# A change to a kernel

A Trainium2 kernel in Tile. Each change is traced through the code before it is run; then its result is given, and at the end why.

## The inputs

From the reference program:

~~~python
D_MODEL = 1024
BATCH = 1
SEQ = 256
DEPTH = 2
MEM_LEN = 256
HEAD_DIM = 64
EPS = 1e-6
A_WIDTH = D_MODEL // 2
A_HEADS = A_WIDTH // HEAD_DIM
MOBA_BLOCK = 256
MOBA_TOPK = 3
MOBA_QCHUNK = 64
B_HEADS = 4
B_VW = D_MODEL // 4
B_DV = B_VW // B_HEADS
B_DK = B_DV // 2
B_KW = B_HEADS * B_DK
GATE_RANK = 16
GATE_TEMP = 16.0
GLA_CHUNK = 64
M_WIDTH = D_MODEL // 4
M_HEADS = 4
M_DH = M_WIDTH // M_HEADS
IN_SPLITS = (A_WIDTH, A_WIDTH, A_WIDTH, A_WIDTH,
             B_KW, B_KW, B_VW, B_VW, GATE_RANK,
             M_WIDTH, M_WIDTH)
IN_PROJ = sum(IN_SPLITS)
kernel_name = "hymba_moba_gla_mem_hybrid"
_drawn_inputs = setup_inputs
def setup_inputs(seed: int = 0) -> dict:
    key = jax.random.key(seed)
    ks = jax.random.split(key, 16)
    f32 = jnp.float32
    def gain(k, shape):
        return 1.0 + 0.02 * jax.random.normal(k, shape, f32)
    return {
        "x": jax.random.normal(ks[0], (BATCH, SEQ, D_MODEL), f32),
        "mem": jax.random.normal(ks[1], (BATCH, MEM_LEN, D_MODEL), f32),
        "g_pre": gain(ks[2], (DEPTH, D_MODEL)),
        "w_in": jax.random.normal(ks[3], (DEPTH, D_MODEL, IN_PROJ), f32) * D_MODEL ** -0.5,
        "g_q_moba": gain(ks[4], (DEPTH, HEAD_DIM)),
        "g_k_moba": gain(ks[5], (DEPTH, HEAD_DIM)),
        "w_gate_up": jax.random.normal(ks[6], (DEPTH, GATE_RANK, B_KW), f32) * GATE_RANK ** -0.5,
        "b_gate_up": 0.1 * jax.random.normal(ks[7], (DEPTH, B_KW), f32),
        "g_gla_out": gain(ks[8], (DEPTH, B_DV)),
        "g_mem": gain(ks[9], (DEPTH, D_MODEL)),
        "w_mem_kv": jax.random.normal(ks[10], (DEPTH, D_MODEL, 2 * M_WIDTH), f32) * D_MODEL ** -0.5,
        "g_q_mem": gain(ks[11], (DEPTH, M_DH)),
        "g_k_mem": gain(ks[12], (DEPTH, M_DH)),
        "w_out": jax.random.normal(ks[13], (DEPTH, D_MODEL, D_MODEL), f32) * (D_MODEL * 2 * DEPTH) ** -0.5,
    }
def setup_inputs(seed=0):
    import zlib
    import numpy as np
    out = dict(_drawn_inputs(seed))
    spreads = {}
    factors = {'mem': 2.72,
     'g_pre': 5.843,
     'g_q_moba': 8.0,
     'g_k_moba': 8.0,
     'w_gate_up': 2.781,
     'b_gate_up': 6.282,
     'g_gla_out': 8.0,
     'g_mem': 8.0,
     'g_q_mem': 8.0,
     'g_k_mem': 8.0}
    for name, (base, spread) in spreads.items():
        noise = np.random.default_rng([zlib.crc32(name.encode()), seed]).standard_normal(out[name].shape)
        drawn = base * np.exp(spread * noise) if base else spread * noise
        out[name] = __import__('jax').numpy.asarray(drawn.astype(out[name].dtype))
    for name, factor in factors.items():
        out[name] = (out[name] * factor).astype(out[name].dtype)
    return out
~~~

## The kernel

This version passes the check below. Parts that the changes do not touch are left out, as marked.

~~~python
from contextlib import ExitStack
import numpy as np
import concourse.bass as bass
import concourse.tile as tile
from concourse import bacc, mybir
from concourse._compat import with_exitstack
from concourse.bass_utils import run_bass_kernel_spmd
F32 = mybir.dt.float32
F32R = mybir.dt.float32r
AF = mybir.ActivationFunctionType
ALU = mybir.AluOpType
AX = mybir.AxisListType.X
P = 128
L = 2
KT = 8
T = 256
EPS = 1e-6
NPRM = 23
LEVELS = (32, 16, 8, 4, 2, 1)
GRANULES = ("kq", "qa0", "ka0", "va0", "qm", "qa1", "ka1", "va1", "ga0", "ga1", "gb", "gm")
ORDER = ("qa0", "ka0", "va0", "mk", "mv", "ga0", "qm", "gm", "qa1", "ka1", "va1", "ga1", "gb")
KORD = (6, 7, 0, 1, 2, 3, 4, 5)
SPLIT = 6.5
MEMPRIO = 6
WARM = 5
C_ID = 0
C_MASK = 128
C_DIAG = 128 + 80
C_HEAD = C_DIAG + 32
N_CONST = C_HEAD + 4
class Plan:
    LAT = {"P": 220.0, "V": 190.0, "S": 220.0, "G": 200.0, "D": 2100.0}
    def __init__(self):
        self.free = dict.fromkeys(self.LAT, 0.0)
        self.ready = []
        self.pending = []
        self.count = 0
        self.table = "exp"
    def spawn(self, gen, prio=0):
        self.ready.append(Task(gen, prio))
    def run(self):
# ... lines 42 to 94 left out
    def __init__(self, gen, prio):
        self.gen, self.base, self.prio, self.value = gen, prio, prio, None
class Event:
    def __init__(self, plan):
        self.plan, self.time, self.waiters, self.data = plan, None, [], None
    def set(self, time, data=None):
        self.time, self.data = time, data
        for t in self.waiters:
            t.value = time
            self.plan.ready.append(t)
        self.waiters = []
class Slots:
    def __init__(self, plan, slots):
        self.plan, self.slots, self.waiters = plan, [(0.0, i, s) for i, s in enumerate(slots)], []
    def take(self, n):
        self.slots.sort(key=lambda s: s[:2])
        got, self.slots = self.slots[:n], self.slots[n:]
        return got, max(g[0] for g in got)
    def release(self, got, time):
        self.slots += [(time, g[1], g[2]) for g in got]
        while self.waiters:
            w = min(self.waiters, key=lambda w: -w[0].base)
            if len(self.slots) < w[1]:
                return
            self.waiters.remove(w)
            w[0].value = self.take(w[1])
            self.plan.ready.append(w[0])
@with_exitstack
def trunk(ctx, tc, xT_d, memT_d, wvr_d, win_d, wmkv_d, wout_d, prm_d, wup_d, cst_d, nb_d, out_d):
    nc = tc.nc
    cp = ctx.enter_context(tc.tile_pool(name="cp", bufs=1))
    sp = ctx.enter_context(tc.tile_pool(name="sp", bufs=1))
    psp = ctx.enter_context(tc.tile_pool(name="psp", bufs=1, space=bass.MemoryType.PSUM))
    V, S, G, TE = nc.vector, nc.scalar, nc.gpsimd, nc.tensor
    plan = Plan()
    uid = [0]
    def small(shape, nm):
        uid[0] += 1
        return sp.tile([P] + shape, F32, name="%s_%d" % (nm, uid[0]))
    def big(shape, nm, dt=F32, parts=P):
        return cp.tile([parts] + shape, dt, name=nm)
    def pool(n, make):
        return Slots(plan, [make(i) for i in range(n)])
    def ev():
        return Event(plan)
    xT = big([KT, T], "xT")
# ... lines 141 to 148 left out
    rect = big([4, P], "rect")
    ad = atd.rearrange("p g h t -> p (g h) t")
    R_t = big([T], "R")
    vb_t, mkT_t, mv_t, qmT_t = (big([2, T], n) for n in ("vb", "mkT", "mv", "qmT"))
    rT, z_t, a_t, b_t = big([T], "rT", parts=16), big([T], "z"), big([T], "az"), big([T], "b")
    kf, qf, qbd = big([T], "kf"), big([T], "qf"), big([4, T], "qbd")
    e2, eb, k2 = big([5, 64], "e2"), big([3, 64], "eb"), big([4, 64], "k2")
    el, kx = big([6, T], "el"), big([3, T], "kx")
    acc, tm = big([8, 32], "acc"), big([8, 16], "tm")
    ob = big([2, T], "ob")
    banks = Slots(plan, [psp.tile([P, 512], F32, name="bank%d" % i) for i in range(8)])
    raws = pool(3, lambda i: big([KT * 272], "raw%d" % i))
    hls = [(big([KT * 272], "wh%d" % i, F32R), big([KT * 272], "wl%d" % i, F32R)) for i in range(2)]
    sqp = pool(2, lambda i: big([2, T], "sq%d" % i))
    nhp = pool(2, lambda i: big([2, T], "nh%d" % i))
    qTp = pool(2, lambda i: big([2, T], "qT%d" % i))
    kTp = pool(2, lambda i: big([2, T], "kT%d" % i))
    vap = pool(2, lambda i: big([2, T], "va%d" % i))
    gtp = pool(2, lambda i: big([2, T], "gt%d" % i))
    gap = pool(2, lambda i: big([2, T], "ga%d" % i))
# ... lines 169 to 172 left out
    zlp = pool(2, lambda i: big([4, P], "zl%d" % i))
    def op(eng, cost, after=0.0, prio=None, table=None):
        return ("op", [(eng, cost)], after, prio, table)
    def vcost(n, rate=1.04):
        return 75 + rate * n
    def scost(n, psum=False, ptr=0):
        return (55 if psum else 95) + 0.83 * n + 93 * ptr
    def gcost(n, scalar=False):
        return 245 + 0.83 * n if scalar else 75 + 2.4 * n
    def copy(dst, src, n, psum, after, prio=None, scale=None, alts="SV"):
        costs = {"S": scost(n, psum, 0 if scale is None else 1),
                 "V": vcost(n, 1.04 if psum else 0.52) + (0 if scale is None else 60),
                 "G": gcost(n, True)}
        eng, t = yield ("op", [(e, costs[e]) for e in alts], after, prio, None)
        if eng == "S":
            if scale is None:
                S.activation(dst, src, AF.Copy)
            else:
                S.activation(dst, src, AF.Copy, scale=scale)
        elif eng == "G":
            G.tensor_scalar(dst, src, 1.0 if scale is None else scale, 1.0, op0=ALU.mult, op1=ALU.mult)
        elif scale is None:
            V.tensor_copy(dst, src)
        else:
            V.tensor_scalar(dst, src, scale, None, op0=ALU.mult)
        return t
    def col(l, i, n=1):
        return prm[:, l, i:i + n]
    def sub(t, n):
        return t[:, :KT * n].rearrange("p (k n) -> p k n", n=n)
    seq = []
    for l in range(L):
        for n in ("vr", "kq", *ORDER):
            if n == "mk":
                seq.append((l, "mT", memT_d, T))
            seq.append((l, n, wvr_d[l], 272) if n == "vr" else (l, n, wmkv_d[l, ("mk", "mv").index(n)], T)
                       if n in ("mk", "mv") else (l, n, win_d[l, GRANULES.index(n)], T))
        seq += [(l, "o%d" % g, wout_d[l, g], T) for g in range(4)]
    wts = {(l, n): [ev() for _ in range(4)] for l, n, _, _ in seq}
    worder = [(l, n) for l, n, _, _ in seq if n != "mT"]
# ... lines 213 to 222 left out
    done = {}
    fed = [0]
    def split_x(src, l, g0, hi, lo, k, t, prio):
        t1 = yield from copy(hi[:, k], src[:, k], T, False, t, prio, col(l, g0 + k), "SG")
        t2 = yield op("V", vcost(T) + 60, t1, prio)
        V.scalar_tensor_tensor(lo[:, k], src[:, k], col(l, g0 + k), hi[:, k].bitcast(F32),
                               op0=ALU.mult, op1=ALU.subtract)
        return t2
    def square_into(src, n, sqs, t, first, prio):
        got, t0 = yield ("acq", sqp, 1)
        sq = got[0][2]
# ... lines 234 to 252 left out
        for i, (l, nm, src, n) in enumerate(seq):
# ... lines 254 to 297 left out
    def first_x(c, t):
        for k in (2 * c, 2 * c + 1):
            t1 = yield from split_x(xT, 0, 0, xh, xl, k, t, 9)
            xev[0][k].set(t1)
    def first_sq(t):
        got, t0 = yield ("acq", sqsp, 1)
        for c in range(4):
            t = yield from square_into(xT[:, 2 * c:2 * c + 2], 2, got[0][2], max(t, t0), c == 0, 5)
        sq_ev[0].set(t, got)
    def split(i, l, nm, n, got, ts):
        raw = sub(got[0][2], n)
        wi = worder.index((l, nm))
        hi, lo = (sub(x, n) for x in hls[wi % 2])
        done[l, nm] = (hi, lo)
        for c in range(4):
            cs = slice(2 * c, 2 * c + 2)
            t0 = 0
            if wi >= 2:
                t0 = yield ("wait", wrel[worder[wi - 2]][c])
            prio = 9 if i <= fed[0] + 1 else SPLIT
            td = yield ("wait", ts[c])
            t1 = yield op("S", scost(2 * n), max(t0, td), prio)
            S.activation(hi[:, cs], raw[:, cs], AF.Copy)
            t2 = yield op("V", vcost(2 * n), t1, prio)
            V.tensor_sub(lo[:, cs], raw[:, cs], hi[:, cs].bitcast(F32))
            wts[l, nm][c].set(t2)
        raws.release(got, t2)
    def memsplit(l, got, t):
# ... lines 326 to 331 left out
        else:
            td = yield ("wait", odone[l - 1])
            t = max(t, td)
        for k in range(KT):
            t1 = yield from split_x(raw, l, 8, oh, ol, k, t, MEMPRIO)
            mev[l][k].set(t1)
        raws.release(got, t1)
    def stats(sq, t, out, Rout):
        got, t0 = yield ("acq", banks, 1)
        ps = got[0][2]
        t = yield op("P", 430, max(t, t0), 9)
        for tt in range(2):
# ... lines 344 to 349 left out
        t1 = yield op("G", 700, t, 9)
        G.tensor_tensor(r, v, nhalf[:, 0:2], op=ALU.pow)
        t = yield op("V", 80, t, 9)
        V.tensor_scalar(e, v, EPS, None, op0=ALU.mult)
        out.set(t1, (r, e))
        if Rout is not None:
            got, t0 = yield ("acq", banks, 1)
            tc_ = yield ("wait", cst_ev)
            ps = got[0][2]
            t = yield op("P", 430, max(t1, t0, tc_), 9)
# ... lines 360 to 363 left out
            V.tensor_copy(R_t, ps[:, :T])
            banks.release(got, t)
            Rout.set(t)
    def headnorm(ps3, e, t, after_read, prio=None):
        v = ps3.rearrange("p t (h d) -> p (t h) d", d=64)
        got, t0 = yield ("acq", sqp, 1)
        sq = got[0][2].rearrange("p t (h d) -> p (t h) d", d=64)
        t = yield op("S", scost(512, True), max(t, t0), prio)
        S.activation(sq, v, AF.Square, scale=0.125)
        ss, c = small([8], "ss"), small([8], "cc")
        t = yield op("V", vcost(512), t, prio)
        V.tensor_reduce(ss, sq, axis=AX, op=ALU.add)
        sqp.release(got, t)
        t = yield op("V", 90, t, prio)
        if e is None:
            V.tensor_scalar(ss, ss, EPS, None, op0=ALU.add)
        else:
            s2 = ss.rearrange("p (t h) -> p t h", t=2)
            V.tensor_tensor(s2, s2, e[:, :, None].to_broadcast([P, 2, 4]), op=ALU.add)
        t = yield op("G", 1620, t, prio)
        G.tensor_tensor(c, ss, nhalf, op=ALU.pow)
        got, t0 = yield ("acq", nhp, 1)
        t = yield op("V", vcost(512), max(t, t0), prio)
        V.tensor_tensor(got[0][2].rearrange("p t (h d) -> p (t h) d", d=64), v,
                        c[:, :, None].to_broadcast([P, 8, 64]), op=ALU.mult)
        after_read(t)
        return got, t
    def transposed(nh, t, prio=None):
        n = nh[0][2]
        got, t0 = yield ("acq", banks, 1)
        ps = got[0][2].rearrange("p (m t) -> p m t", m=2)
        tc_ = yield ("wait", cst_ev)
        t = yield op("P", 440, max(t, t0, tc_), prio)
        for m in range(2):
            for tt in range(2):
                TE.transpose(ps[:, m, tt * P:tt * P + P], n[:, tt, m * P:m * P + P], ident)
        nhp.release(nh, t)
        return got, ps, t
    def vr_evac(l, got, t):
        tr = yield ("wait", rs_ev[l])
        rs = rs_ev[l].data[0]
        t = max(t, tr)
        rb = small([2, 16], "rb")
        for tt in range(2):
            t1 = yield op("V", 140, t)
            V.tensor_scalar(rb[:, tt], got[tt][2][:, 256:272], rs[:, tt:tt + 1], None, op0=ALU.mult)
        t2 = 0
        for tt in range(2):
            t2 = yield from copy(vb_t[:, tt], got[tt][2][:, :T], T, True, t, None, rs[:, tt:tt + 1])
        banks.release(got, max(t1, t2))
        got, t0 = yield ("acq", banks, 1)
        tc_ = yield ("wait", cst_ev)
        ps = got[0][2]
        t = yield op("P", 220, max(t0, t1, tc_))
        for tt in range(2):
            TE.transpose(ps[:16, tt * P:tt * P + P], rb[:, tt], ident)
        t = yield op("V", vcost(T), t)
        V.tensor_copy(rT, ps[:16, :T])
        banks.release(got, t)
        got, t0 = yield ("acq", banks, 1)
        ps = got[0][2]
        t = yield op("P", 440, max(t, t0))
        TE.matmul(ps[:, :T], lhsT=wup[:, l], rhs=rT, start=True, stop=True)
        t = yield op("S", scost(T, True, 1), t)
        S.activation(z_t, ps[:, :T], AF.Identity, bias=col(l, 20))
        banks.release(got, t)
        t = yield op("S", scost(T), t)
        S.activation(a_t, z_t, AF.Abs)
        t = yield op("S", scost(T), t, table="exp")
        S.activation(a_t, a_t, AF.Exp, scale=-1.0)
        t = yield op("S", scost(T), t, None, "ln")
        S.activation(a_t, a_t, AF.Ln, bias=1.0)
        t = yield op("V", vcost(T), t)
        V.scalar_tensor_tensor(z_t, z_t, 0.0, a_t, op0=ALU.min, op1=ALU.subtract)
        t = yield op("V", vcost(T), t)
        V.tensor_tensor_scan(b_t, rst, z_t, 0.0, op0=ALU.mult, op1=ALU.add)
        b_ev[l].set(t, max(t1, t2))
    def kq_evac(l, got, t):
        tr = yield ("wait", R_ev[l])
        ps = got[0][2]
        t = max(t, tr)
        t1 = yield op("V", vcost(T), t)
        V.tensor_tensor(kf, ps[:, 0:T], R_t, op=ALU.mult)
        t2 = yield op("V", vcost(T), t)
        V.tensor_tensor(qf, ps[:, T:2 * T], R_t, op=ALU.mult)
        banks.release(got, t2)
        t = t2
        for h in range(4):
            t = yield op("G", gcost(T, True), t2)
            G.tensor_scalar(qbd[:, h], qf, cst[:, C_HEAD + h:C_HEAD + h + 1], 1.0, op0=ALU.mult, op1=ALU.mult)
        tb = yield ("wait", b_ev[l])
        yield from gla(l, t, t1, tb)
    def gla(l, tq, tk, tb):
# ... lines 457 to 468 left out
        t1 = yield op("S", scost(192), tb, table="exp")
        S.activation(eb, bc[:, 1:4], AF.Exp, scale=1.0 / 16)
        t = yield op("S", scost(320), t, table="exp")
        S.activation(e2, e2, AF.Exp, scale=1.0 / 16)
        te = max(t, t1, tq)
# ... lines 474 to 477 left out
        got, t0 = yield ("acq", zlp, 1)
# ... lines 479 to 483 left out
        bk, t0 = yield ("acq", banks, 1)
        t = yield op("P", 860, max(t, t3, t0))
        TE.matmul(bk[0][2], lhsT=k2[:, 0:2], rhs=z7, start=True, stop=True)
# ... lines 487 to 489 left out
        got, t0 = yield ("acq", zlp, 1)
# ... lines 491 to 494 left out
        bk, t0 = yield ("acq", banks, 1)
# ... lines 496 to 499 left out
        zlp.release(got, t)
        t = yield from copy(ad[0:64, :, 64:128], p6[0:64], 512, True, t)
        banks.release(bk, t)
        t = tb
        for i, s in enumerate(LEVELS):
            n = T // (2 * s)
            bv = b.rearrange("p (n t) -> p n t", t=2 * s)
            evw = el[:, i].rearrange("p (n t) -> p n t", t=2 * s)
            ref = bv[:, :, s - 1:s].to_broadcast([P, n, s])
            t = yield op("V", vcost(128), tb)
            V.tensor_tensor(evw[:, :, 0:s], ref, bv[:, :, 0:s], op=ALU.subtract)
            t = yield op("V", vcost(128), tb)
            V.tensor_tensor(evw[:, :, s:2 * s], bv[:, :, s:2 * s], ref, op=ALU.subtract)
        te = [0, 0]
        for c in range(2):
            te[c] = yield op("S", scost(768), t, table="exp")
            S.activation(el[:, 3 * c:3 * c + 3], el[:, 3 * c:3 * c + 3], AF.Exp, scale=1.0 / 16)
        bk, t0 = yield ("acq", banks, 1)
        pd = bk[0][2][:, :256].rearrange("p (g h t) -> p g h t", g=2, h=4)
        t = yield op("P", 860, max(tq, tk, t0))
# ... lines 520 to 524 left out
        V.tensor_tensor(acc, pd.rearrange("p g h t -> p (g h) t"),
                        cst[:, None, C_DIAG:C_DIAG + 32].to_broadcast([P, 8, 32]), op=ALU.mult)
        banks.release(bk, ta)
        tkx = 0
        t32 = 0
        for i, s in enumerate(LEVELS):
            n = T // (2 * s)
            if i % 3 == 0:
                tkx = yield op("V", vcost(768), max(tkx, te[i // 3]))
                V.tensor_tensor(kx, el[:, i:i + 3], kf[:, None, :].to_broadcast([P, 3, T]), op=ALU.mult)
            got, t0 = yield ("acq", zlp, 1)
            z = got[0][2]
            qv = qbd.rearrange("p h (n t) -> p h n t", t=2 * s)
            evw = el[:, i].rearrange("p (n t) -> p n t", t=2 * s)
            tz = yield op("G", gcost(512), max(t0, te[i // 3]))
            G.tensor_tensor(z.rearrange("p h (n t) -> p h n t", t=s), qv[:, :, :, s:2 * s],
                            evw[:, None, :, s:2 * s].to_broadcast([P, 4, n, s]), op=ALU.mult)
            bk, t0 = yield ("acq", banks, 1)
# ... lines 543 to 572 left out
        bk, t0 = yield ("acq", banks, 1)
        po = bk[0][2].rearrange("p (a t) -> p a t", a=2)
# ... lines 575 to 579 left out
            hs = slice(64 * h, 64 * h + 64)
            TE.matmul(po[:, 1, hs], lhsT=rect[:, h], rhs=vb_t[:, 0, hs], start=True, stop=False)
            TE.matmul(po[:, 1, hs], lhsT=atd[:, 1, h], rhs=vb_t[:, 1, hs], start=False, stop=True)
        nh, t = yield from headnorm(po, None, t, lambda tt: banks.release(bk, tt))
        bk2, ps, t = yield from transposed(nh, t)
        tr = yield ("wait", R_ev[l])
        t = yield op("V", vcost(512) + 60, max(t, tr))
        V.scalar_tensor_tensor(ob, ps, col(l, 22), R_t[:, None, :].to_broadcast([P, 2, T]),
                               op0=ALU.mult, op1=ALU.mult)
        banks.release(bk2, t)
        ob_ev[l].set(t)
    ob_ev = [ev() for _ in range(L)]
    def qk_evac(l, nm, got, t, out, scale):
        e_ev = mrs_ev if nm == "mk" else rs_ev[l]
        te = yield ("wait", e_ev)
        ps = got[0][2].rearrange("p (a t) -> p a t", a=2)
        nh, t = yield from headnorm(ps, e_ev.data[1], max(t, te), lambda tt: banks.release(got, tt))
        bk, ps, t = yield from transposed(nh, t)
        if nm in ("mk", "qm"):
            dst, slot, t0 = (mkT_t if nm == "mk" else qmT_t), None, 0
        else:
            slot, t0 = yield ("acq", qTp if nm[0] == "q" else kTp, 1)
            dst = slot[0][2]
        t = yield from copy(dst, ps, 512, True, max(t, t0), None, scale)
        banks.release(bk, t)
        out.set(t, (dst, slot))
    def val_evac(l, nm, got, t, out):
        e_ev = mrs_ev if nm == "mv" else rs_ev[l]
        te = yield ("wait", e_ev)
        rs = e_ev.data[0]
        ps = got[0][2].rearrange("p (a t) -> p a t", a=2)
        if nm == "mv":
            dst, slot, t0 = mv_t, None, 0
        else:
            slot, t0 = yield ("acq", vap, 1)
            dst = slot[0][2]
        for tt in range(2):
            t1 = yield from copy(dst[:, tt], ps[:, tt], T, True, max(t, te, t0), None, rs[:, tt:tt + 1])
        banks.release(got, t1)
        out.set(t1, (dst, slot))
    def gate_evac(l, nm, got, t, out):
        tr = yield ("wait", R_ev[l])
        ps = got[0][2].rearrange("p (a t) -> p a t", a=2)
        gs, t0 = yield ("acq", gtp, 1)
        g = gs[0][2]
        t = yield op("V", vcost(512), max(t, tr, t0))
        V.tensor_tensor(g, ps, R_t[:, None, :].to_broadcast([P, 2, T]), op=ALU.mult)
        banks.release(got, t)
        hs, t0 = yield ("acq", sqp, 1)
        th = hs[0][2]
        t = yield op("S", scost(512), max(t, t0), table="exp")
        S.activation(th, g, AF.Tanh, scale=0.5)
        slot, t0 = yield ("acq", gap, 1)
        t = yield op("V", vcost(512), max(t, t0))
        V.scalar_tensor_tensor(slot[0][2], th, 1.0, g, op0=ALU.add, op1=ALU.mult)
        gtp.release(gs, t)
        sqp.release(hs, t)
        out.set(t, (slot[0][2], slot))
    def gb_evac(l, got, m, t):
        tr = yield ("wait", R_ev[l])
        to = yield ("wait", ob_ev[l])
        ps = got[0][2][:, :T]
        gs, t0 = yield ("acq", gtp, 1)
        g, g2 = (gs[0][2][:, j] for j in range(2))
        t1 = yield op("V", vcost(T), max(t, tr, t0), 10)
        V.tensor_tensor(g, ps, R_t, op=ALU.mult)
        t2 = yield op("V", vcost(T), max(t, to), 10)
        V.tensor_tensor(g2, ps, ob[:, m], op=ALU.mult)
        banks.release(got, t2)
        t = yield op("S", scost(T), t1, 10, table="exp")
        S.activation(g, g, AF.Tanh, scale=0.5)
        t = yield op("V", vcost(T), max(t, t2), 10)
        V.scalar_tensor_tensor(g2, g, 1.0, g2, op0=ALU.add, op1=ALU.mult)
        yield from put_o(l, g2, 4 + m, t, 10)
        gtp.release(gs, oev[l][4 + m].time)
    def put_o(l, src, k, t, prio=None):
        tm_ = yield ("wait", mdone[l])
        t = max(t, tm_)
        t1 = yield op("S", scost(T), t, prio)
        S.activation(oh[:, k], src, AF.Copy)
        t2 = yield op("V", vcost(T), t1, prio)
        V.tensor_sub(ol[:, k], src, oh[:, k].bitcast(F32))
        oev[l][k].set(t2)
    def attend(l, kind, pi, kt, qe, ke, ve, ge, last):
        tq = yield ("wait", qe)
        tk = yield ("wait", ke)
        i = pi % 2
        qT, kT = qe.data[0][:, i], ke.data[0][:, i]
        pes, t0 = yield ("acq", pep, 1)
        pe = pes[0][2]
        bk, t1 = yield ("acq", banks, 2)
# ... lines 671 to 674 left out
        else:
            rng = [(0, 256), (256, 512)]
        for qt, (a, b) in enumerate(rng):
            tx = yield op("P", 440 if b - a == 128 else 870, t)
            for hh in range(2):
                ds = slice(64 * hh, 64 * hh + 64)
                TE.matmul(bk[hh][2][:, a:b], lhsT=qT[ds, qt * P:qt * P + P], rhs=kT[ds, 0:b - a],
                          start=True, stop=True)
            tp[qt] = tx
        mn, sm, rc = (small([2, 2], n) for n in ("mn", "sm", "rc"))
        tn = []
        for hh in range(2):
# ... lines 687 to 721 left out
        pts, t0 = yield ("acq", ptsp, 1)
# ... lines 723 to 729 left out
        for hh in range(2):
# ... lines 731 to 741 left out
        bk, t1 = yield ("acq", banks, 1)
        po = bk[0][2]
# ... lines 744 to 752 left out
        os_, t0 = yield ("acq", ofp, 1)
# ... lines 754 to 767 left out
        V.tensor_tensor(xs, xs, ps, op=ALU.add)
# ... lines 769 to 774 left out
        t1 = yield from split_x(xT, l + 1, 0, xh, xl, k, t, 9)
# ... lines 776 to 787 left out
    x_sq, x_n = {}, [0] * (L + 1)
    def mms(ps, l, kind, w, act, k, m, first, lastk):
        (wh, wl), (ah, al) = w, act
        ms = slice(m * P, m * P + P)
        if kind == "t":
            prs = ((ah[:, k, ms], wh[:, k]), (ah[:, k, ms], wl[:, k]), (al[:, k, ms], wh[:, k]))
        else:
            prs = ((wh[:, k, ms], ah[:, k]), (wh[:, k, ms], al[:, k]), (wl[:, k, ms], ah[:, k]))
        for j, (a, b) in enumerate(prs):
            TE.matmul(ps, lhsT=a, rhs=b, start=(first and j == 0), stop=(lastk and j == 2))
    uses = {}
    def feed(l, nm, k, t):
        key = (l, nm, k // 2)
        uses[key] = uses.get(key, 0) + 1
        if uses[key] == 4:
            wrel[l, nm][k // 2].set(t)
    def main():
# ... lines 805 to 807 left out
        idx = {(l, n): i for i, (l, n, _, _) in enumerate(seq)}
        for l in range(L):
            plan.spawn(start_stats(l), 9)
            E = {n: ev() for n in ORDER}
            lasts = {}
            for nm in ("vr", "kq", *ORDER):
                fed[0] = idx[l, nm]
                kind = "f" if nm in ("kq", "ga0", "ga1", "gb", "gm") else "t"
                act, aev = ((oh, ol), mev[l]) if nm in ("mk", "mv") else ((xh, xl), xev[l])
                nbk = 2 if nm in ("vr", "gb") else 1
                n = 272 if nm == "vr" else T
                bk, tb = yield ("acq", banks, nbk)
                t = 0
                order = [(k, m) for k in range(KT) for m in range(2)]
                if nm != "vr":
                    order.sort(key=lambda o: o[1])
                for k, m in order:
                    tw = yield ("wait", wts[l, nm][k // 2])
                    tx = yield ("wait", aev[k])
                    w = done[l, nm]
                    t = yield op("P", 327 * n / 256, max(tb, tw, tx))
                    ps = bk[m][2][:, :n] if nbk == 2 else bk[0][2][:, m * T:m * T + T]
                    mms(ps, l, kind, w, act, k, m, k == 0, k == KT - 1)
                    if nm == "gb" and k == KT - 1:
                        plan.spawn(gb_evac(l, [bk[m]], m, t), 10)
                    feed(l, nm, k, t)
                if nm == "mv":
                    mdone[l].set(t)
                if nm == "vr":
                    plan.spawn(vr_evac(l, bk, t), 7)
                elif nm == "kq":
                    plan.spawn(kq_evac(l, bk, t), 6)
                elif nm in ("va0", "va1", "mv"):
                    plan.spawn(val_evac(l, nm, bk, t, E[nm]), 8)
                elif nm == "gb":
                    pass
                elif nm[0] == "g":
                    plan.spawn(gate_evac(l, nm, bk, t, E[nm]), 7)
                else:
                    plan.spawn(qk_evac(l, nm, bk, t, E[nm],
                                       {"qa": col(l, 16), "qm": col(l, 18)}.get(nm[:2])), 8)
                if nm == "ka0" or nm == "ka1":
                    h = int(nm[2])
                    last = [2]
                    for i in range(2):
                        plan.spawn(attend(l, "a", 2 * h + i, 2 * h + i, E["qa%d" % h], E["ka%d" % h],
                                          E["va%d" % h], E["ga%d" % h], last), 7)
                if nm == "qm":
                    last = [2]
                    for i in range(2):
                        plan.spawn(attend(l, "m", i, 6 + i, E["qm"], E["mk"], E["mv"], E["gm"], last), 7)
            for g in range(4):
                nm = "o%d" % g
                fed[0] = idx[l, nm]
# ... lines 862 to 867 left out
                def fin(t, m, bk=bk, left=left):
                    left[0] -= 1
                    if len(bk) == 2:
                        banks.release([bk[m]], t)
                    elif left[0] == 0:
                        banks.release(bk, t)
                for k, m in order:
                    tw = yield ("wait", wts[l, nm][k // 2])
                    to = yield ("wait", oev[l][k])
                    w = done[l, nm]
                    t = yield op("P", 327, max(tb, tw, to))
# ... lines 879 to 884 left out
    def start_stats(l):
        t = yield ("wait", sq_ev[l])
        yield from stats(sq_ev[l].data, t, rs_ev[l], R_ev[l])
    def setup():
        t = prm_ready
        for l in range(L):
            for j in (16, 18):
                yield op("V", 140, 6000)
                V.scalar_tensor_tensor(col(l, j), col(l, j), -0.125 if j == 16 else 0.125, col(l, j + 1),
                                       op0=ALU.mult, op1=ALU.mult)
            yield op("V", 140, 6000)
            V.tensor_scalar(col(l, 22), col(l, 21), 0.5, None, op0=ALU.mult)
# ... lines 897 to 930 left out
def kernel(x, mem, g_pre, w_in, g_q_moba, g_k_moba, w_gate_up, b_gate_up, g_gla_out,
# ... lines 932 to 936 left out
    def fm(t):
        return np.ascontiguousarray(t[0].T.reshape(KT, P, T).transpose(1, 0, 2))
    def gran(w, cols):
        n = len(cols)
        return np.ascontiguousarray(w[:, cols].reshape(KT, P, n).transpose(1, 0, 2)).reshape(P, KT * n)
# ... lines 942 to 948 left out
    vr = np.concatenate([r(2304, 2560), r(2816, 2832)])
# ... lines 950 to 954 left out
    for l in range(L):
        prm[:, l, 0:8] = a["g_pre"][l].reshape(KT, P).T
        prm[:, l, 8:16] = a["g_mem"][l].reshape(KT, P).T
        for i, n in enumerate(("g_q_moba", "g_k_moba", "g_q_mem", "g_k_mem")):
            prm[:, l, 16 + i] = np.tile(a[n][l], 2)
        prm[:, l, 20] = a["b_gate_up"][l]
        prm[:, l, 21] = np.tile(a["g_gla_out"][l], 2)
# ... lines 962 to 967 left out
    ins = [nc.dram_tensor(n, v.shape, mybir.dt.from_np(v.dtype), kind="ExternalInput").ap()
           for n, v in arrays.items()]
    out = nc.dram_tensor("out_0_dram", (P, KT, T), mybir.dt.from_np(a["x"].dtype), kind="ExternalOutput").ap()
# ... lines 971 to 976 left out
~~~

## The check

Each version is built for the chip and then run in the instruction-level simulator with its race detector on. The run must end, and the outputs must be finite and agree with the reference within bounds. A version can fail by a data race, a semaphore race, a deadlock, NaN or inf, wrong values, a read of memory that it has not written, or a refusal by the build. The simulator fills memory that was never written with NaN and refuses most reads of bytes that still belong to an earlier tile. Tile gives a tile its slot at its first write; tiles of one tag take their slots in the order in which the code first writes them, while other ready work may be reordered; a deadlock over slots is found when the kernel is built. The race detector takes semaphore waits and drains, with what follows from them, as order. Queue order serves between TensorE's matmuls and transposes, except in the row-tile case below; on another engine it does not order a compute instruction's write after an earlier compute instruction's read, whatever the distance. It also counts as data races, when nothing orders them, two engines on one PSUM bank and 32-partition quadrant, reads included; two matmuls from different row tiles of one tiling mode into one bank and quadrant; and two Pool instructions in which different Q7 cores both read or both write the same 16 partitions, the cores being counted from each operand's start partition. A wait on an engine's compute instruction covers its earlier compute instructions. Most reads of SBUF or PSUM bytes last written under another tensor's name are refused, padding included.

## Change 1, to the kernel above

~~~diff
--- before.py
+++ after.py
@@ -18,9 +18,11 @@
 NPRM = 23
 LEVELS = (32, 16, 8, 4, 2, 1)
 GRANULES = ("kq", "qa0", "ka0", "va0", "qm", "qa1", "ka1", "va1", "ga0", "ga1", "gb", "gm")
-ORDER = ("qa0", "ka0", "va0", "mk", "mv", "ga0", "qm", "gm", "qa1", "ka1", "va1", "ga1", "gb")
+UNITS = (("ga0", "va0 va1", "qa0 ka0", "mk mv", "qm", "qa1 ka1", "gm", "ga1", "gb"),
+         ("va0 va1", "qa0 ka0", "mk mv", "ga0", "qm", "qa1 ka1", "gm", "ga1", "gb"))
 KORD = (6, 7, 0, 1, 2, 3, 4, 5)
-SPLIT = 6.5
+PAIRK = 0
+SPLIT = 6
 MEMPRIO = 6
 WARM = 5
 C_ID = 0
@@ -149,20 +151,22 @@
     rect = big([4, P], "rect")
     ad = atd.rearrange("p g h t -> p (g h) t")
     R_t = big([T], "R")
-    vb_t, mkT_t, mv_t, qmT_t = (big([2, T], n) for n in ("vb", "mkT", "mv", "qmT"))
+    vb_t, mv_t = (big([2, T], n) for n in ("vb", "mv"))
     rT, z_t, a_t, b_t = big([T], "rT", parts=16), big([T], "z"), big([T], "az"), big([T], "b")
     kf, qf, qbd = big([T], "kf"), big([T], "qf"), big([4, T], "qbd")
     e2, eb, k2 = big([5, 64], "e2"), big([3, 64], "eb"), big([4, 64], "k2")
-    el, kx = big([6, T], "el"), big([3, T], "kx")
+    el, kx = big([3, T], "el"), big([3, T], "kx")
     acc, tm = big([8, 32], "acc"), big([8, 16], "tm")
     ob = big([2, T], "ob")
     banks = Slots(plan, [psp.tile([P, 512], F32, name="bank%d" % i) for i in range(8)])
     raws = pool(3, lambda i: big([KT * 272], "raw%d" % i))
-    hls = [(big([KT * 272], "wh%d" % i, F32R), big([KT * 272], "wl%d" % i, F32R)) for i in range(2)]
+    whi, wlo = (big([2, KT * 272], n, F32R) for n in ("whi", "wlo"))
     sqp = pool(2, lambda i: big([2, T], "sq%d" % i))
     nhp = pool(2, lambda i: big([2, T], "nh%d" % i))
-    qTp = pool(2, lambda i: big([2, T], "qT%d" % i))
-    kTp = pool(2, lambda i: big([2, T], "kT%d" % i))
+    qTp = pool(1, lambda i: (big([2, P], "qfT"), big([2, P], "qh", F32R), big([2, P], "ql", F32R)))
+    kTp = pool(1, lambda i: (big([2, P], "kfT"), big([2, T], "kh", F32R), big([2, T], "kl", F32R)))
+    qm_t = (None, big([2, T], "qmh", F32R), big([2, T], "qml", F32R))
+    mk_t = (None, big([2, T], "mkh", F32R), big([2, T], "mkl", F32R))
     vap = pool(2, lambda i: big([2, T], "va%d" % i))
     gtp = pool(2, lambda i: big([2, T], "gt%d" % i))
     gap = pool(2, lambda i: big([2, T], "ga%d" % i))
@@ -202,7 +206,7 @@
         return t[:, :KT * n].rearrange("p (k n) -> p k n", n=n)
     seq = []
     for l in range(L):
-        for n in ("vr", "kq", *ORDER):
+        for n in ("vr kq " + " ".join(UNITS[l])).split():
             if n == "mk":
                 seq.append((l, "mT", memT_d, T))
             seq.append((l, n, wvr_d[l], 272) if n == "vr" else (l, n, wmkv_d[l, ("mk", "mv").index(n)], T)
@@ -307,7 +311,7 @@
     def split(i, l, nm, n, got, ts):
         raw = sub(got[0][2], n)
         wi = worder.index((l, nm))
-        hi, lo = (sub(x, n) for x in hls[wi % 2])
+        hi, lo = (sub(x[:, wi % 2], n) for x in (whi, wlo))
         done[l, nm] = (hi, lo)
         for c in range(4):
             cs = slice(2 * c, 2 * c + 2)
@@ -364,15 +368,18 @@
             V.tensor_copy(R_t, ps[:, :T])
             banks.release(got, t)
             Rout.set(t)
-    def headnorm(ps3, e, t, after_read, prio=None):
-        v = ps3.rearrange("p t (h d) -> p (t h) d", d=64)
+    def headnorm(parts, e, after_read, prio=None):
         got, t0 = yield ("acq", sqp, 1)
-        sq = got[0][2].rearrange("p t (h d) -> p (t h) d", d=64)
-        t = yield op("S", scost(512, True), max(t, t0), prio)
-        S.activation(sq, v, AF.Square, scale=0.125)
+        sq = got[0][2]
+        t = t0
+        for ps, a, t1 in parts:
+            n = ps.shape[1]
+            t2 = yield op("S", scost(n * T, True), max(t1, t0), prio)
+            S.activation(sq[:, a:a + n], ps, AF.Square, scale=0.125)
+            t = max(t, t2)
         ss, c = small([8], "ss"), small([8], "cc")
         t = yield op("V", vcost(512), t, prio)
-        V.tensor_reduce(ss, sq, axis=AX, op=ALU.add)
+        V.tensor_reduce(ss, sq.rearrange("p t (h d) -> p (t h) d", d=64), axis=AX, op=ALU.add)
         sqp.release(got, t)
         t = yield op("V", 90, t, prio)
         if e is None:
@@ -383,9 +390,13 @@
         t = yield op("G", 1620, t, prio)
         G.tensor_tensor(c, ss, nhalf, op=ALU.pow)
         got, t0 = yield ("acq", nhp, 1)
-        t = yield op("V", vcost(512), max(t, t0), prio)
-        V.tensor_tensor(got[0][2].rearrange("p t (h d) -> p (t h) d", d=64), v,
-                        c[:, :, None].to_broadcast([P, 8, 64]), op=ALU.mult)
+        t = max(t, t0)
+        for ps, a, _ in parts:
+            n = ps.shape[1]
+            v = ps.rearrange("p t (h d) -> p (t h) d", d=64)
+            t = yield op("V", vcost(n * T), t, prio)
+            V.tensor_tensor(got[0][2][:, a:a + n].rearrange("p t (h d) -> p (t h) d", d=64), v,
+                            c[:, 4 * a:4 * a + 4 * n, None].to_broadcast([P, 4 * n, 64]), op=ALU.mult)
         after_read(t)
         return got, t
     def transposed(nh, t, prio=None):
@@ -500,20 +511,6 @@
         zlp.release(got, t)
         t = yield from copy(ad[0:64, :, 64:128], p6[0:64], 512, True, t)
         banks.release(bk, t)
-        t = tb
-        for i, s in enumerate(LEVELS):
-            n = T // (2 * s)
-            bv = b.rearrange("p (n t) -> p n t", t=2 * s)
-            evw = el[:, i].rearrange("p (n t) -> p n t", t=2 * s)
-            ref = bv[:, :, s - 1:s].to_broadcast([P, n, s])
-            t = yield op("V", vcost(128), tb)
-            V.tensor_tensor(evw[:, :, 0:s], ref, bv[:, :, 0:s], op=ALU.subtract)
-            t = yield op("V", vcost(128), tb)
-            V.tensor_tensor(evw[:, :, s:2 * s], bv[:, :, s:2 * s], ref, op=ALU.subtract)
-        te = [0, 0]
-        for c in range(2):
-            te[c] = yield op("S", scost(768), t, table="exp")
-            S.activation(el[:, 3 * c:3 * c + 3], el[:, 3 * c:3 * c + 3], AF.Exp, scale=1.0 / 16)
         bk, t0 = yield ("acq", banks, 1)
         pd = bk[0][2][:, :256].rearrange("p (g h t) -> p g h t", g=2, h=4)
         t = yield op("P", 860, max(tq, tk, t0))
@@ -525,18 +522,29 @@
         V.tensor_tensor(acc, pd.rearrange("p g h t -> p (g h) t"),
                         cst[:, None, C_DIAG:C_DIAG + 32].to_broadcast([P, 8, 32]), op=ALU.mult)
         banks.release(bk, ta)
-        tkx = 0
-        t32 = 0
+        tkx = tz = t32 = 0
         for i, s in enumerate(LEVELS):
             n = T // (2 * s)
             if i % 3 == 0:
-                tkx = yield op("V", vcost(768), max(tkx, te[i // 3]))
-                V.tensor_tensor(kx, el[:, i:i + 3], kf[:, None, :].to_broadcast([P, 3, T]), op=ALU.mult)
+                for j in range(3):
+                    s2 = LEVELS[i + j]
+                    n2 = T // (2 * s2)
+                    bv = b.rearrange("p (n t) -> p n t", t=2 * s2)
+                    evw = el[:, j].rearrange("p (n t) -> p n t", t=2 * s2)
+                    ref = bv[:, :, s2 - 1:s2].to_broadcast([P, n2, s2])
+                    t = yield op("V", vcost(128), max(tb, tz))
+                    V.tensor_tensor(evw[:, :, 0:s2], ref, bv[:, :, 0:s2], op=ALU.subtract)
+                    t = yield op("V", vcost(128), max(tb, tz))
+                    V.tensor_tensor(evw[:, :, s2:2 * s2], bv[:, :, s2:2 * s2], ref, op=ALU.subtract)
+                te = yield op("S", scost(768), t, table="exp")
+                S.activation(el, el, AF.Exp, scale=1.0 / 16)
+                tkx = yield op("V", vcost(768), max(tkx, te))
+                V.tensor_tensor(kx, el, kf[:, None, :].to_broadcast([P, 3, T]), op=ALU.mult)
             got, t0 = yield ("acq", zlp, 1)
             z = got[0][2]
             qv = qbd.rearrange("p h (n t) -> p h n t", t=2 * s)
-            evw = el[:, i].rearrange("p (n t) -> p n t", t=2 * s)
-            tz = yield op("G", gcost(512), max(t0, te[i // 3]))
+            evw = el[:, i % 3].rearrange("p (n t) -> p n t", t=2 * s)
+            tz = yield op("G", gcost(512), max(t0, te))
             G.tensor_tensor(z.rearrange("p h (n t) -> p h n t", t=s), qv[:, :, :, s:2 * s],
                             evw[:, None, :, s:2 * s].to_broadcast([P, 4, n, s]), op=ALU.mult)
             bk, t0 = yield ("acq", banks, 1)
@@ -580,7 +588,7 @@
             hs = slice(64 * h, 64 * h + 64)
             TE.matmul(po[:, 1, hs], lhsT=rect[:, h], rhs=vb_t[:, 0, hs], start=True, stop=False)
             TE.matmul(po[:, 1, hs], lhsT=atd[:, 1, h], rhs=vb_t[:, 1, hs], start=False, stop=True)
-        nh, t = yield from headnorm(po, None, t, lambda tt: banks.release(bk, tt))
+        nh, t = yield from headnorm([(po, 0, t)], None, lambda tt: banks.release(bk, tt))
         bk2, ps, t = yield from transposed(nh, t)
         tr = yield ("wait", R_ev[l])
         t = yield op("V", vcost(512) + 60, max(t, tr))
@@ -589,34 +597,48 @@
         banks.release(bk2, t)
         ob_ev[l].set(t)
     ob_ev = [ev() for _ in range(L)]
-    def qk_evac(l, nm, got, t, out, scale):
+    def qk_evac(l, nm, parts, rel, out, scale):
         e_ev = mrs_ev if nm == "mk" else rs_ev[l]
         te = yield ("wait", e_ev)
-        ps = got[0][2].rearrange("p (a t) -> p a t", a=2)
-        nh, t = yield from headnorm(ps, e_ev.data[1], max(t, te), lambda tt: banks.release(got, tt))
+        nh, t = yield from headnorm([(ps, a, max(t, te)) for ps, a, t in parts], e_ev.data[1], rel)
         bk, ps, t = yield from transposed(nh, t)
         if nm in ("mk", "qm"):
-            dst, slot, t0 = (mkT_t if nm == "mk" else qmT_t), None, 0
+            dst, slot, t0 = (mk_t if nm == "mk" else qm_t), None, 0
         else:
             slot, t0 = yield ("acq", qTp if nm[0] == "q" else kTp, 1)
             dst = slot[0][2]
-        t = yield from copy(dst, ps, 512, True, max(t, t0), None, scale)
+        t = max(t, t0)
+        f, hi, lo = dst
+        w = hi.shape[2]
+        t1 = 0
+        if f is not None:
+            t1 = yield from copy(f, ps[:, :, 0:P], T, True, t, None, scale)
+        src = ps[:, :, T - w:T]
+        t = yield from copy(hi, src, 2 * w, True, t, None, scale)
+        t = yield op("V", vcost(2 * w) + (0 if scale is None else 60), t)
+        if scale is None:
+            V.tensor_sub(lo, src, hi.bitcast(F32))
+        else:
+            V.scalar_tensor_tensor(lo, src, scale, hi.bitcast(F32), op0=ALU.mult, op1=ALU.subtract)
+        t = max(t, t1)
         banks.release(bk, t)
         out.set(t, (dst, slot))
-    def val_evac(l, nm, got, t, out):
+    def val_evac(l, nm, parts, rel, out):
         e_ev = mrs_ev if nm == "mv" else rs_ev[l]
         te = yield ("wait", e_ev)
         rs = e_ev.data[0]
-        ps = got[0][2].rearrange("p (a t) -> p a t", a=2)
         if nm == "mv":
             dst, slot, t0 = mv_t, None, 0
         else:
             slot, t0 = yield ("acq", vap, 1)
             dst = slot[0][2]
-        for tt in range(2):
-            t1 = yield from copy(dst[:, tt], ps[:, tt], T, True, max(t, te, t0), None, rs[:, tt:tt + 1])
-        banks.release(got, t1)
-        out.set(t1, (dst, slot))
+        t2 = 0
+        for ps, a, t in parts:
+            for j in range(ps.shape[1]):
+                t1 = yield from copy(dst[:, a + j], ps[:, j], T, True, max(t, te, t0), None, rs[:, a + j:a + j + 1])
+                t2 = max(t1, t2)
+        rel(t2)
+        out.set(t2, (dst, slot))
     def gate_evac(l, nm, got, t, out):
         tr = yield ("wait", R_ev[l])
         ps = got[0][2].rearrange("p (a t) -> p a t", a=2)
@@ -664,7 +686,8 @@
         tq = yield ("wait", qe)
         tk = yield ("wait", ke)
         i = pi % 2
-        qT, kT = qe.data[0][:, i], ke.data[0][:, i]
+        qf_, qh, ql = (x if x is None else x[:, i] for x in qe.data[0])
+        kf_, kh, kl = (x if x is None else x[:, i] for x in ke.data[0])
         pes, t0 = yield ("acq", pep, 1)
         pe = pes[0][2]
         bk, t1 = yield ("acq", banks, 2)
@@ -675,11 +698,17 @@
         else:
             rng = [(0, 256), (256, 512)]
         for qt, (a, b) in enumerate(rng):
-            tx = yield op("P", 440 if b - a == 128 else 870, t)
+            tx = yield op("P", 440 if b - a == P else 660, t)
             for hh in range(2):
                 ds = slice(64 * hh, 64 * hh + 64)
-                TE.matmul(bk[hh][2][:, a:b], lhsT=qT[ds, qt * P:qt * P + P], rhs=kT[ds, 0:b - a],
-                          start=True, stop=True)
+                so = bk[hh][2][:, a:b]
+                if b - a == P:
+                    TE.matmul(so, lhsT=qf_[ds], rhs=kf_[ds], start=True, stop=True)
+                else:
+                    qs = slice(0, P) if kind == "a" else slice(qt * P, qt * P + P)
+                    TE.matmul(so, lhsT=qh[ds, qs], rhs=kh[ds], start=True, stop=False)
+                    TE.matmul(so, lhsT=qh[ds, qs], rhs=kl[ds], start=False, stop=False)
+                    TE.matmul(so, lhsT=ql[ds, qs], rhs=kh[ds], start=False, stop=True)
             tp[qt] = tx
         mn, sm, rc = (small([2, 2], n) for n in ("mn", "sm", "rc"))
         tn = []
@@ -795,6 +824,27 @@
             prs = ((wh[:, k, ms], ah[:, k]), (wh[:, k, ms], al[:, k]), (wl[:, k, ms], ah[:, k]))
         for j, (a, b) in enumerate(prs):
             TE.matmul(ps, lhsT=a, rhs=b, start=(first and j == 0), stop=(lastk and j == 2))
+    def mms2(ps, act, k, m, first, lastk):
+        ah, al = act
+        ms, ns = slice(m * P, m * P + P), slice(k * T, k * T + T)
+        prs = ((ah[:, k, ms], whi[:, :, ns]), (ah[:, k, ms], wlo[:, :, ns]), (al[:, k, ms], whi[:, :, ns]))
+        for j, (a, b) in enumerate(prs):
+            TE.matmul(ps, lhsT=a, rhs=b, start=(first and j == 0), stop=(lastk and j == 2))
+    def evac(l, nm, parts, rel, E):
+        if nm in ("va0", "va1", "mv"):
+            plan.spawn(val_evac(l, nm, parts, rel, E[nm]), 8)
+        else:
+            plan.spawn(qk_evac(l, nm, parts, rel, E[nm], {"qa": col(l, 16), "qm": col(l, 18)}.get(nm[:2])), 8)
+        if nm == "ka0" or nm == "ka1":
+            h = int(nm[2])
+            last = [2]
+            for i in range(2):
+                plan.spawn(attend(l, "a", 2 * h + i, 2 * h + i, E["qa%d" % h], E["ka%d" % h],
+                                  E["va%d" % h], E["ga%d" % h], last), 7)
+        if nm == "qm":
+            last = [2]
+            for i in range(2):
+                plan.spawn(attend(l, "m", i, 6 + i, E["qm"], E["mk"], E["mv"], E["gm"], last), 7)
     uses = {}
     def feed(l, nm, k, t):
         key = (l, nm, k // 2)
@@ -808,54 +858,64 @@
         idx = {(l, n): i for i, (l, n, _, _) in enumerate(seq)}
         for l in range(L):
             plan.spawn(start_stats(l), 9)
-            E = {n: ev() for n in ORDER}
+            E = {n: ev() for n in GRANULES + ("mk", "mv")}
             lasts = {}
-            for nm in ("vr", "kq", *ORDER):
+            for unit in ("vr", "kq", *UNITS[l]):
+                names = unit.split()
+                nm = names[-1]
                 fed[0] = idx[l, nm]
                 kind = "f" if nm in ("kq", "ga0", "ga1", "gb", "gm") else "t"
                 act, aev = ((oh, ol), mev[l]) if nm in ("mk", "mv") else ((xh, xl), xev[l])
-                nbk = 2 if nm in ("vr", "gb") else 1
+                nbk = 2 if nm in ("vr", "gb") or len(names) == 2 else 1
                 n = 272 if nm == "vr" else T
                 bk, tb = yield ("acq", banks, nbk)
                 t = 0
                 order = [(k, m) for k in range(KT) for m in range(2)]
-                if nm != "vr":
+                if len(names) == 2:
+                    order.sort(key=lambda o: (max(o[0], PAIRK), o[1]))
+                elif nm != "vr":
                     order.sort(key=lambda o: o[1])
+                ends = [0, 0]
                 for k, m in order:
-                    tw = yield ("wait", wts[l, nm][k // 2])
+                    tw = 0
+                    for x in names:
+                        tx = yield ("wait", wts[l, x][k // 2])
+                        tw = max(tw, tx)
                     tx = yield ("wait", aev[k])
-                    w = done[l, nm]
-                    t = yield op("P", 327 * n / 256, max(tb, tw, tx))
-                    ps = bk[m][2][:, :n] if nbk == 2 else bk[0][2][:, m * T:m * T + T]
-                    mms(ps, l, kind, w, act, k, m, k == 0, k == KT - 1)
+                    if len(names) == 2:
+                        t = yield op("P", 645, max(tb, tw, tx))
+                        mms2(bk[m][2].rearrange("p (a n) -> p a n", a=2), act, k, m, k == 0, k == KT - 1)
+                    else:
+                        t = yield op("P", 327 * n / 256, max(tb, tw, tx))
+                        ps = bk[m][2][:, :n] if nbk == 2 else bk[0][2][:, m * T:m * T + T]
+                        mms(ps, l, kind, done[l, nm], act, k, m, k == 0, k == KT - 1)
+                    ends[m] = t
                     if nm == "gb" and k == KT - 1:
                         plan.spawn(gb_evac(l, [bk[m]], m, t), 10)
-                    feed(l, nm, k, t)
+                    for x in names:
+                        feed(l, x, k, t)
                 if nm == "mv":
                     mdone[l].set(t)
                 if nm == "vr":
                     plan.spawn(vr_evac(l, bk, t), 7)
                 elif nm == "kq":
                     plan.spawn(kq_evac(l, bk, t), 6)
-                elif nm in ("va0", "va1", "mv"):
-                    plan.spawn(val_evac(l, nm, bk, t, E[nm]), 8)
                 elif nm == "gb":
                     pass
                 elif nm[0] == "g":
                     plan.spawn(gate_evac(l, nm, bk, t, E[nm]), 7)
+                elif len(names) == 1:
+                    evac(l, nm, [(bk[0][2].rearrange("p (a t) -> p a t", a=2), 0, t)],
+                         lambda t, bk=bk: banks.release(bk, t), E)
                 else:
-                    plan.spawn(qk_evac(l, nm, bk, t, E[nm],
-                                       {"qa": col(l, 16), "qm": col(l, 18)}.get(nm[:2])), 8)
-                if nm == "ka0" or nm == "ka1":
-                    h = int(nm[2])
-                    last = [2]
-                    for i in range(2):
-                        plan.spawn(attend(l, "a", 2 * h + i, 2 * h + i, E["qa%d" % h], E["ka%d" % h],
-                                          E["va%d" % h], E["ga%d" % h], last), 7)
-                if nm == "qm":
-                    last = [2]
-                    for i in range(2):
-                        plan.spawn(attend(l, "m", i, 6 + i, E["qm"], E["mk"], E["mv"], E["gm"], last), 7)
+                    reads = []
+                    def rel(t, bk=bk, reads=reads):
+                        reads.append(t)
+                        if len(reads) == 2:
+                            banks.release(bk, max(reads))
+                    for x in names:
+                        o = worder.index((l, x)) % 2 * T
+                        evac(l, x, [(bk[m][2][:, None, o:o + T], m, ends[m]) for m in range(2)], rel, E)
             for g in range(4):
                 nm = "o%d" % g
                 fed[0] = idx[l, nm]
~~~

### Trace

1. Hunks in order.
 - Constants: `ORDER` becomes two per-layer `UNITS` with pairs; `PAIRK = 0`, `SPLIT = 6`.
 - Buffers: `mkT`, `qmT` go; `el` shrinks from 6 to 3 levels; `hls` becomes `whi`, `wlo` of [2, 2176]; `qTp`, `kTp` become one slot of three tiles each; `qm_t`, `mk_t` are triples.
 - `seq` and `split` follow the new names.
 - `headnorm` takes a list of (ps, a, t) parts.
 - `gla`: the `el` fill moves into the level loop, three levels at a time.
 - `qk_evac` writes f, hi and lo; `val_evac` takes parts and `rel`.
 - `attend`: the 256-wide score product becomes three F32R matmuls.
 - `mms2`, `evac` and the `main` loop handle pairs over two banks.

2. Weight indices. Layer 0 has vr, kq, then 13 names: ga0 2, va0 3, va1 4, qa0 5, ka0 6, mk 7, mv 8, qm 9, qa1 10, ka1 11, gm 12, ga1 13, gb 14; o0 to o3 are 15 to 18. Layer 1 starts with vr 19, kq 20, va0 21, va1 22. `mT` is not in `worder`, and mk and mv are neighbours there. Each pair therefore has one even and one odd index, hence both halves of `whi`. In `mms2`, `ns = slice(k * T, k * T + T)` must match `sub(x[:, wi % 2], n)`: for n = 256 that places k at 256k. It matches; no pair has n = 272.

3. Do pair outputs land where the evacuation reads? The moving operand is [128, 2, 256], 512 columns, one bank exactly, into `bk[m][2]` viewed [128, 2, 256]. Half a carries the weight of parity a, and the reader uses `o = worder.index((l, x)) % 2 * T`. For va0 (3) o = 256, for va1 (4) o = 0: correct. One start at k = 0 covers the whole bank; k = 7, j = 2 ends it. No second group opens there meanwhile.

4. Are weights overwritten too early? `split` of index wi waits for `wrel[worder[wi - 2]][c]`. In a pair, `feed` is called for both names at each (k, m); key k//2 reaches 4 after two k and two m. With `PAIRK = 0` the order is (0,0), (0,1), (1,0), (1,1), so chunk 0 is freed after the fourth step, and the last chunk after (7,1). The overwriting activation is emitted after those matmuls, and Tile orders the write behind them. The 272-wide vr in half 0, followed by ga0: new chunk c covers 512c to 512c+512, old chunks end at 544c+544, so it meets only old chunks c-1 and c, both used by then. The reverse overlap, vr 19 after o2 (17), has the same index, parity and widths as before; the order of the o units is partly left out.

5. Can the splits block? The pair (w, w+1) needs w-2 and w-1 released. Both belong to units that `main` has finished issuing before this pair. `fed[0]` is the last name's index, which only affects priority. Three raws cover mT, mk, mv. No cycle appears.

6. `headnorm`. For a pair each part is [128, 1, 256]; squares go to `sq[:, m:m+1]`, so both halves of `sq` are written before the reduce. `c[:, 4 * a:4 * a + 4 * n, None]` gives columns 0:4 and 4:8. In the (t h) order these are the heads of token tile 0 and 1. The single-part call gives a = 0, n = 2: the old code. The size-1 axis from `None` merges with h, which has no stride conflict.

7. Bank release. `reads` collects one call from each of two evacuations; `qk_evac` calls via `after_read` once, `val_evac` once. The second call comes after both readers' instructions are emitted. Two readers on one bank from ScalarE and VectorE would collide, but Tile serializes same-bank pairs of engines.

8. `qk_evac` contents. For q of kind a, `f` gets tokens 0:128, and `w` = 128 makes `ps[:, :, 128:256]` the hi/lo source, the second query tile. For k, f gets keys 0:128 and w = 256 gives all keys. For qm and mk, f is None and w = 256. Attend reads `qf_[ds]` with `kf_[ds]` for the 128-wide range, and `qh[ds, 0:128]` with `kh[ds]` otherwise, or `qt * P` for the memory heads. Does the memory branch ever touch None? Its ranges are (0,256) and (256,512), both 256 wide, so no. The kind-a ranges are left out; the code distinguishes width 128, consistent with a causal split. Every byte read is written under its own name.

9. Operand legality. `scalar_tensor_tensor(lo, src, scale, hi.bitcast(F32))` has one PSUM tensor input, within the limit of one that the Trainium skill's PSUM page states. Scale is a [P, 1] pointer. Matmul pairs are F32R with F32R and F32 with F32. VectorE may now write hi through `copy` with "SV"; whatever rounding it gives, lo is taken from the stored hi, so hi + lo still represents the value. Score error is then of the order of the dropped lo·lo term, like the projections' three products.

10. Accumulation in attend. Each 256-wide region runs start, middle, stop consecutively into `bk[hh]`. A second region's start clears only bits; the finished region's data stays, as the Trainium skill's PSUM page says. Rows 0:64 go to bank 0 and 64:128 to bank 1, so different row tiles do not share a bank in this loop.

11. `el` reuse. At i = 0 levels 32, 16, 8 fill slots 0 to 2, then Exp, `kx`, and z for i = 0, 1, 2 using `el[:, i % 3]`. At i = 3 levels 4, 2, 1 overwrite; all three earlier z and `kx` reads precede in code, so Tile tracks the WAR. At i = 5 slot 2 holds level 1. Each fill writes both halves of every 2s window, 256 columns in all. Removed waits: `te[i // 3]` is replaced by `te`. Lines 543 to 572 are left out.

12. Single q/k slots: is there a deadlock? The qa1 and ka1 evacuations hold two transposed banks while waiting for the h = 0 slots. Those need va0 and ga0: in layer 0 both are issued before qa0; in layer 1 ga0 follows before qa1. Their `put_o` waits on `mdone`, set at the unit "mk mv", also ahead of qa1. Two stuck banks leave six. `gap` has two slots: ga0 and gm take them, ga1 waits with one `sqp` and one `gtp`, and h = 0 frees ga0 without qa1. No cycle closes.

13. Space. `mkT` and `qmT` -4096, `el` -3072, q slot -4096 + 3072, k slot -4096 + 5120, `qmh`, `qml`, `mkh`, `mkl` +8192: net +1024 bytes per partition. The total cannot be formed with buffers left out; growth is small.

14. Weighing. No step reached a fault. The riskiest new access is the pair's moving read of both halves of `whi`, closed by the `feed` loop over `names` and the wait on `wrel`. Residual risk lies in the tight slot pools and SBUF total. The forecast is that the version should pass.

Verdict before the run: it passes the check (chance of passing: 75 in 100).

### Result

The version passed the check.

## Why change 1 passed

A near version deadlocked:

~~~text
DeadlockException: Deadlock detected!
Tile qf_115 (needed by I-489, InstActivation from kernel.py::193) is waiting for a slot of tag 'qf' (without tag= or offset=, a tile's tag is its name) of pool 'cp' (bufs=1); all of that tag's slots are held by qf_86.
If the tiles on a line above must be live at the same time, raise bufs= for their tag or give some of them another tag.
  line 990, in kernel: with tile.TileContext(nc) as tc:
~~~

From that version to this one (the hunks that bear on the fault; 12 others are left out):

~~~diff
--- before.py
+++ after.py
@@ -159,8 +161,8 @@
     banks = Slots(plan, [psp.tile([P, 512], F32, name="bank%d" % i) for i in range(8)])
     raws = pool(3, lambda i: big([KT * 272], "raw%d" % i))
-    hls = [(big([KT * 272], "wh%d" % i, F32R), big([KT * 272], "wl%d" % i, F32R)) for i in range(2)]
+    whi, wlo = (big([2, KT * 272], n, F32R) for n in ("whi", "wlo"))
     sqp = pool(2, lambda i: big([2, T], "sq%d" % i))
     nhp = pool(2, lambda i: big([2, T], "nh%d" % i))
-    qTp = pool(1, lambda i: (big([2, P], "qf"), big([2, P], "qh", F32R), big([2, P], "ql", F32R)))
+    qTp = pool(1, lambda i: (big([2, P], "qfT"), big([2, P], "qh", F32R), big([2, P], "ql", F32R)))
     kTp = pool(1, lambda i: (big([2, P], "kfT"), big([2, T], "kh", F32R), big([2, T], "kl", F32R)))
     qm_t = (None, big([2, T], "qmh", F32R), big([2, T], "qml", F32R))
~~~

Tile keys slots by a tile's tag, which is its name when none is given; the message states this rule, and pool `cp` has `bufs=1`. A new buffer that reuses a live buffer's name therefore competes for that buffer's only slot.

The easiest break is in the new triples. `kq_evac`'s operands already include `kf, qf, qbd = big([T], "kf"), big([T], "qf"), big([4, T], "qbd")` in the same pool. The near version made `qTp` with `big([2, P], "qf")`; this version writes `big([2, P], "qfT")`, beside `kfT`, so each has its own slot.

In the near run, `qf_115`, needed by I-489, an InstActivation, found the only slot of tag `qf` held by `qf_86`. The message names the tiles. Likely `qf_86` is the `[T]` buffer that `kq_evac` fills, created first, and I-489 the scaled copy into the first query tile. `qf` is written again by `kq_evac` in layer 1, after `qTp`'s tile is due in layer 0, so the slot cannot be freed in time.

The near diff also changes the weight buffers, and 12 of its hunks are not shown. No separate run isolates the rename, but the message names the tag. Being a build-time deadlock, it gave no program for a chip.

The trace in hindsight. The forecast was right. Recounted: indices 2 to 14, chunk ranges, column offsets and the net +1024 bytes all agree.

No step compared the new tile names with existing ones. Step 8's "Every byte read is written under its own name" concerns writers, not slots, and step 12's deadlock search covered `Slots` queues, not Tile's tags. The decisive risk was thus left open; the other reasons are sound.

Step 4 rested partly on left-out `o` order, step 8 on the kind-a ranges, step 12 on `attend`'s releases. The pass settles those doubts, and space, for the simulator and build.

To carry over. When a change adds tiles to a pool with `bufs=1` and no tag, compare every new name with the names already in that pool: two tiles of one name that must be live at the same time deadlock the build over their one slot, unless `bufs=` is raised for their tag.
